# A change to a kernel

A Trainium2 kernel in raw Bass. Each change is traced through the code before it is run; then its result is given, and at the end why.

## The inputs

From the reference program:

~~~python
D_MODEL = 1024
BATCH = 1
SEQ = 1024
DEPTH = 1
D_MIX = D_MODEL
D_HGRN = D_MIX // 2
D_CONV = D_MIX - D_HGRN
HGRN_HEAD_DIM = 128
HGRN_HEADS = D_HGRN // HGRN_HEAD_DIM
CHUNK = 64
CONV_WIDTH = 31
CONV_PAD = CONV_WIDTH // 2
N_IN = 5 * D_HGRN + 2 * D_CONV
PEER_HEADS = 8
PEER_KEYS = 128
PEER_EXPERTS = PEER_KEYS * PEER_KEYS
PEER_TOPK = 16
PEER_DKEY = 256
PEER_HALF = PEER_DKEY // 2
PEER_BLOCK = 128
EPS = 1e-6
kernel_name = 'hgrn2_conformer_peer_hybrid_encoder'
_drawn_inputs = setup_inputs
def setup_inputs(seed: int = 0) -> dict:
    key = jax.random.key(seed)
    ks = jax.random.split(key, 24)
    nrm = jax.random.normal
    f32 = jnp.float32
    Dm = D_MODEL
    return {
        'x': nrm(ks[0], (BATCH, SEQ, Dm), f32),
        'c': nrm(ks[1], (BATCH, Dm), f32),
        'ada_w': nrm(ks[2], (DEPTH, Dm, 6 * Dm), f32) * (0.5 * Dm ** -0.5),
        'ada_b': nrm(ks[3], (DEPTH, 6 * Dm), f32) * 0.02,
        'norm_mix_g': 1.0 + 0.05 * nrm(ks[4], (DEPTH, Dm), f32),
        'w_in': nrm(ks[5], (DEPTH, Dm, N_IN), f32) * Dm ** -0.5,
        'lb_gamma_fwd': 0.1 * nrm(ks[6], (DEPTH + 1, D_HGRN), f32),
        'lb_gamma_bwd': 0.1 * nrm(ks[7], (DEPTH + 1, D_HGRN), f32),
        'hgrn_norm_g': 1.0 + 0.05 * nrm(ks[8], (DEPTH, D_HGRN), f32),
        'conv_w': nrm(ks[9], (DEPTH, CONV_WIDTH, D_CONV), f32) * CONV_WIDTH ** -0.5,
        'conv_b': 0.02 * nrm(ks[10], (DEPTH, D_CONV), f32),
        'conv_ln_g': 1.0 + 0.05 * nrm(ks[11], (DEPTH, D_CONV), f32),
        'conv_ln_b': 0.02 * nrm(ks[12], (DEPTH, D_CONV), f32),
        'w_out': nrm(ks[13], (DEPTH, D_MIX, Dm), f32) * D_MIX ** -0.5,
        'norm_ffn_g': 1.0 + 0.05 * nrm(ks[14], (DEPTH, Dm), f32),
        'peer_wq': nrm(ks[15], (DEPTH, Dm, PEER_HEADS * PEER_DKEY), f32) * Dm ** -0.5,
        'peer_keys1': nrm(ks[16], (DEPTH, PEER_KEYS, PEER_HALF), f32) * PEER_HALF ** -0.5,
        'peer_keys2': nrm(ks[17], (DEPTH, PEER_KEYS, PEER_HALF), f32) * PEER_HALF ** -0.5,
        'peer_u': nrm(ks[18], (DEPTH, PEER_EXPERTS, Dm), f32) * Dm ** -0.5,
        'peer_v': nrm(ks[19], (DEPTH, PEER_EXPERTS, Dm), f32),
        'final_ada_w': nrm(ks[20], (Dm, 2 * Dm), f32) * (0.5 * Dm ** -0.5),
        'final_ada_b': 0.02 * nrm(ks[21], (2 * Dm,), f32),
        'final_norm_g': 1.0 + 0.05 * nrm(ks[22], (Dm,), f32),
    }
def setup_inputs(seed=0):
    import zlib
    import numpy as np
    out = dict(_drawn_inputs(seed))
    spreads = {}
    factors = {'norm_mix_g': 2.798,
     'lb_gamma_fwd': 8.0,
     'lb_gamma_bwd': 8.0,
     'hgrn_norm_g': 3.813,
     'conv_b': 16.163,
     'conv_ln_g': 11.946,
     'conv_ln_b': 29.683,
     'norm_ffn_g': 3.073}
    for name, (base, spread) in spreads.items():
        noise = np.random.default_rng([zlib.crc32(name.encode()), seed]).standard_normal(out[name].shape)
        drawn = base * np.exp(spread * noise) if base else spread * noise
        out[name] = __import__('jax').numpy.asarray(drawn.astype(out[name].dtype))
    for name, factor in factors.items():
        out[name] = (out[name] * factor).astype(out[name].dtype)
    return out
~~~

## The kernel

This version passes the check below. Parts that the changes do not touch are left out, as marked.

~~~python
from contextlib import ExitStack
import numpy as np
import concourse.bass as bass
from concourse import mybir
F32 = mybir.dt.float32
BF16 = mybir.dt.bfloat16
F32R = mybir.dt.float32r
U32 = mybir.dt.uint32
I32 = mybir.dt.int32
ALU = mybir.AluOpType
ACT = mybir.ActivationFunctionType
AX = mybir.AxisListType
P = 128
T = 1024
D = 1024
DC = D // P
HALF = 512
HEADS = 4
CHUNK = 64
NCH = T // CHUNK
CONV_W = 31
PAD = CONV_W // 2
CONV_C = 4
# ... lines 24 to 33 left out
NB = T // P
# ... lines 35 to 44 left out
KB = 1024
BASE = 16512
R0 = BASE
F0 = BASE + 128 * KB
C0 = F0 + 72 * KB
# ... lines 50 to 54 left out
def constants(nc, m, io, sem):
    dma = sem("cols_in")
    with nc.Block() as block:
# ... lines 58 to 63 left out
        def _(pool):
            pool.memset(m.ones[:, :], 1.0)
            pool.memset(m.ident[:, :], 0.0)
# ... lines 67 to 70 left out
            pool.affine_select(out=m.ident[:, :], in_=m.ident[:, :], compare_op=ALU.not_equal, fill=1.0,
# ... lines 72 to 80 left out
            pool.tensor_copy(m.turn[:, :], m.ident[:, :])
            pool.drain()
def step1(nc, m, io, sem):
    at = m.at
    x = at("s1_x", [P, DC, T], F32, F0)
    ada = at("s1_ada", [P, 2, DC, D], F32, R0 + 64 * KB)
    acc = at("s1_acc", [P, 2, D], F32, F0 + 62 * KB)
    sq = at("s1_sq", [P, 2, T], F32, F0 + 32 * KB)
    r = at("s1_r", [P, T], F32, F0 + 48 * KB)
    raw = at("s1_raw", [P, 2, T], F32, F0 + 40 * KB)
    LO_POOL = 3
    lbt = at("s1_lbt", [P, 8, HEADS], F32, F0 + 61 * KB)
    col = m.col
    ctx = ExitStack()
    with ctx:
        ps_mod = ctx.enter_context(nc.psum_tensor("s1_mod", [P, 2 * DC], F32))
        ps_ss = ctx.enter_context(nc.psum_tensor("s1_ss", [P, T], F32))
# ... lines 98 to 105 left out
        def _(sp):
            for k in range(DC):
                sp.dma_start(x[:, k, :], io["xT"][k]).then_inc(x_in[k], 16)
            for n in range(4):
                v, ks = n // 2, slice(n % 2 * 4, n % 2 * 4 + 4)
# ... lines 111 to 115 left out
        def _(act):
# ... lines 117 to 127 left out
            for n in range(2):
                act.wait_ge(w_in[n], 16)
                act.activation(m.w_hi[n][:, :, :].rearrange("p k m -> p (k m)"), raw[:, n, :], ACT.Copy)\
                    .then_inc(w_rounded, 1)
            for k in range(DC):
                act.wait_ge(y_ready, k + 1)
                act.activation(m.hn_hi[:, k, :], x[:, k, :], ACT.Copy).then_inc(hi_ready, 1)
        @block.gpsimd
        def _(pool):
            pool.wait_ge(r_ready, 1)
            for k in range(DC):
                pool.tensor_tensor(x[:, k, :], x[:, k, :], r[:, :], ALU.mult).then_inc(xn_ready, 1)
# ... lines 140 to 147 left out
        def _(pe):
            for k in range(DC):
                pe.wait_ge(sq_ready, k + 1)
                for h in range(2):
                    mm = pe.matmul(ps_ss[:, h * HALF:(h + 1) * HALF], m.ones[:, :],
                                   sq[:, k % 2, h * HALF:(h + 1) * HALF], start=(k == 0), stop=(k == DC - 1))
                mm.then_inc(sq_used, 1)
# ... lines 155 to 163 left out
        def _(dve):
            def accumulate(v):
                for k in range(DC):
                    if k % 4 == 0:
                        dve.wait_ge(ada_in[2 * v + k // 4], 16)
                    if k == 0:
                        dve.tensor_scalar(acc[:, v, :], ada[:, v, k, :], m.cact[:, k:k + 1], None, ALU.mult)
                    else:
                        dve.scalar_tensor_tensor(acc[:, v, :], ada[:, v, k, :], m.cact[:, k:k + 1], acc[:, v, :],
                                                 ALU.mult, ALU.add)
# ... lines 174 to 186 left out
            dve.tensor_scalar(r[:, :], ps_ss[:, :], 1.0 / D, EPS, ALU.mult, ALU.add)
# ... lines 188 to 191 left out
            for d in range(2):
                dve.tensor_tensor(lbt[:, d, :], lbt[:, 4 + 2 * d, :], lbt[:, 5 + 2 * d, :], ALU.add)
# ... lines 194 to 196 left out
            for d in range(2):
                dve.tensor_tensor(m.lb[:, d, :], lbt[:, 4 + 2 * d, :], lbt[:, 2 + d, :], ALU.mult)
            dve.drain()
            dve.tensor_scalar(m.omlb[:, :, :], m.lb[:, :, :], -1.0, 1.0, ALU.mult, ALU.add)
            dve.wait_ge(mod_ready, 1)
            dve.tensor_tensor(m.mods[:, 0:2, :], ps_mod[:, :].rearrange("p (v k) -> p v k", v=2),
                              col("mod_b")[:, 0:2 * DC].rearrange("p (v k) -> p v k", v=2), ALU.add)
            dve.drain()
            dve.scalar_tensor_tensor(m.mods[:, 1, :], m.mods[:, 1, :], 1.0, col("g_mix"), ALU.add, ALU.mult)
# ... lines 206 to 209 left out
            for k in range(DC):
                dve.wait_ge(xn_ready, k + 1)
                dve.tensor_scalar(x[:, k, :], x[:, k, :], m.mods[:, 1, k:k + 1],
                                  m.mods[:, 0, k:k + 1], ALU.mult, ALU.add).then_inc(y_ready, 1)
                if 2 <= k < DC - LO_POOL + 2:
                    remainder(k - 2)
class Weights:
# ... lines 217 to 229 left out
    def round(self, act, pair, s):
        act.wait_ge(self.arrived[s], pair * 16 + 16)
        act.wait_ge(self.used, pair * 2 + s + 1)
        act.activation(self.hi[s][:, :, :], self.raw[s][:, :, :], ACT.Copy).then_inc(self.rounded, 1)
# ... lines 234 to 239 left out
def project(pe, out, w_hi, w_lo, x_hi, x_lo, ks=range(DC)):
    for k in ks:
        for h in range(2):
            c = slice(h * HALF, (h + 1) * HALF)
            pe.matmul(out[:, c], w_hi[:, k, :], x_hi[:, k, c], start=(k == 0), stop=False)
            pe.matmul(out[:, c], w_hi[:, k, :], x_lo[:, k, c], start=False, stop=False)
        for h in range(2):
            c = slice(h * HALF, (h + 1) * HALF)
            mm = pe.matmul(out[:, c], w_lo[:, k, :], x_hi[:, k, c], start=False, stop=(k == DC - 1))
    return mm
def head_inputs(m):
    h, W = Mem(), 4 * KB
    h.low = [m.at(f"head_low{d}", [P, T], F32, F0 + W * d) for d in range(2)]
    h.kk = [m.at(f"head_k{d}", [P, T], F32, F0 + W * (2 + d)) for d in range(2)]
    h.q, h.vT = (m.at(f"head_{n}", [P, T], F32, F0 + W * k) for n, k in (("q", 4), ("vT", 5)))
    return h
def step2(nc, m, io, sem):
    at, col = m.at, m.col
    A_SLOTS, A_PER = 3, 12
    head0 = m.head
    f = F0 + 28 * KB
# ... lines 261 to 267 left out
    e = R0 + 80 * KB
# ... lines 269 to 273 left out
    with ctx:
        w = Weights(m, sem, "s2w", f + 30 * KB)
        ps = [ctx.enter_context(nc.psum_tensor(f"s2_ps{s}", [P, T], F32)) for s in range(2)]
        ps_mu = ctx.enter_context(nc.psum_tensor("s2_mu", [P, T], F32))
        ps_var = ctx.enter_context(nc.psum_tensor("s2_var", [P, T], F32))
# ... lines 279 to 306 left out
        def _(act):
# ... lines 308 to 311 left out
            def scale_rows(c, items):
                for i in items:
                    if i == 0:
                        act.activation(ccol[:, :], m.cact[:, bass.ds(c * 2, 2)], ACT.Copy)
# ... lines 316 to 318 left out
                    act.activation(prod[:, i % 2, :], ada[:, i % A_SLOTS, :], ACT.Copy,
                                   scale=ccol[:, i // 6:i // 6 + 1])
                    act.drain().then_inc(prod_ready, 1)
                    act.sem_inc(ada_used, 1)
            def take(n):
                act.wait_ge(w.used, H0 + n + 3)
                src = ps[n % 2][:, :]
                if n < 2:
                    act.activation(head0.low[n][:, :], src, ACT.Sigmoid)
                    act.activation(head0.kk[n][:, :], src, ACT.Sigmoid, scale=-1.0)
                elif n == 2:
                    act.activation(head0.q[:, :], src, ACT.Silu)
                else:
                    act.activation(head0.vT[:, :], src, ACT.Copy)
# ... lines 333 to 359 left out
            for c in range(CONV_C):
                act.wait_ge(xr, c + 1)
                lg, lb = COL["ln_g"][0] + c, COL["ln_b"][0] + c
                act.activation(acc[:, c, :], acc[:, c, :], ACT.Silu, scale=m.cols[:, lg:lg + 1],
# ... lines 364 to 368 left out
        def _(pool):
# ... lines 370 to 373 left out
            def add_rows(c, items):
                for i in items:
# ... lines 376 to 378 left out
                    pool.tensor_tensor(vec[:, i % 6, :], vec[:, i % 6, :], prod[:, i % 2, :], ALU.add)\
# ... lines 380 to 390 left out
        def _(pe):
# ... lines 392 to 408 left out
            for c in range(CONV_C):
                pe.wait_ge(conv_done, c + 1)
                for h in range(2):
                    mm = pe.matmul(ps_mu[:, h * HALF:(h + 1) * HALF], m.ones[:, :],
                                   acc[:, c, h * HALF:(h + 1) * HALF], start=(c == 0), stop=(c == CONV_C - 1))
            mm.then_inc(mu_ready, 1)
            for c in range(CONV_C):
                pe.wait_ge(sq_ready, c + 1)
                for h in range(2):
                    mm = pe.matmul(ps_var[:, h * HALF:(h + 1) * HALF], m.ones[:, :],
                                   sq[c % 2][:, h * HALF:(h + 1) * HALF], start=(c == 0), stop=(c == CONV_C - 1))
                mm.then_inc(sq_used, 1)
            pe.drain().then_inc(var_ready, 1)
            pe.wait_ge(vec_ready, 1)
            for v in range(6):
                for c in range(DC):
                    mm = pe.matmul(ps_mu[:, v * DC + c:v * DC + c + 1], vec[:, v, c * P:(c + 1) * P], m.ones[:, 0:1],
# ... lines 426 to 428 left out
        def _(dve):
# ... lines 430 to 433 left out
            with dve.Fori(0, CONV_C) as c:
# ... lines 435 to 438 left out
                dve.tensor_tensor(hp[:, PAD:PAD + T], ps[1][:, :], sig[:, :], ALU.mult).then_inc(glu_done, 1)
                dve.drain()
                dve.tensor_scalar(work[:, :], hp[:, 0:T], tap[:, 0:1], tap[:, CONV_W:CONV_W + 1], ALU.mult, ALU.add)
                for k in range(1, CONV_W):
                    dve.drain()
                    dst = work[:, :] if k < CONV_W - 1 else acc[:, bass.ds(c, 1), :].rearrange("p a t -> p (a t)")
                    dve.scalar_tensor_tensor(dst, hp[:, k:k + T], tap[:, k:k + 1], work[:, :], ALU.mult, ALU.add)
                dve.drain().then_inc(conv_done, 1)
            dve.wait_ge(mu_ready, 1)
            for c in range(CONV_C):
                dve.scalar_tensor_tensor(acc[:, c, :], ps_mu[:, :], -1.0 / DCONV, acc[:, c, :], ALU.mult, ALU.add)
                dve.drain().then_inc(d_ready, 1)
            dve.wait_ge(var_ready, 1)
            dve.tensor_scalar(r[:, :], ps_var[:, :], 1.0 / DCONV, EPS, ALU.mult, ALU.add)
# ... lines 453 to 455 left out
            for c in range(CONV_C):
                dve.tensor_tensor(acc[:, c, :], acc[:, c, :], r[:, :], ALU.mult).then_inc(xr, 1)
            dve.wait_ge(mod_ready, 1)
            dve.tensor_tensor(m.mods[:, 2:8, :], ps_mu[:, 0:6 * DC].rearrange("p (v k) -> p v k", v=6),
                              col("mod_b")[:, 2 * DC:].rearrange("p (v k) -> p v k", v=6), ALU.add)
            dve.drain()
            for v, g in ((4, "g_ffn"), (7, "g_fin")):
                dve.scalar_tensor_tensor(m.mods[:, v, :], m.mods[:, v, :], 1.0, col(g), ALU.add, ALU.mult)
            dve.drain()
def step3(nc, m, io, sem):
    at = m.at
    W = 4 * KB
    f = [F0 + n * W for n in range(18)]
    low, kk, q, vT = m.head.low, m.head.kk, m.head.q, m.head.vT
    vtok = at("s3_vtok", [P, NB, P], F32, f[7])
# ... lines 471 to 475 left out
    e = R0 + 80 * KB
    state = [at(f"s3_state{d}", [P, NCH, P], F32, e + 8 * KB * d) for d in range(2)]
    st = [at(f"s3_st{d}", [P, NB, P], F32, e + 16 * KB + W * d) for d in range(2)]
    kt = [at(f"s3_kt{d}", [P, NB, P], F32, e + 24 * KB + W * d) for d in range(2)]
# ... lines 480 to 484 left out
    with ctx:
        w = Weights(m, sem, "s3w", e + 33 * KB)
        ps = [ctx.enter_context(nc.psum_tensor(f"s3_ps{s}", [P, T], F32)) for s in range(2)]
        po = ctx.enter_context(nc.psum_tensor("s3_po", [P, T], F32))
        pm = [ctx.enter_context(nc.psum_tensor(f"s3_pm{s}", [P, HALF], F32)) for s in range(2)]
# ... lines 490 to 506 left out
        def allowed(quad, d):
            t0 = quad // 2 * CHUNK + (quad % 2 * 32 if d == 0 else 0)
            t1 = quad // 2 * CHUNK + (CHUNK if d == 0 else quad % 2 * 32 + 32)
            return slice(32 * quad, 32 * quad + 32), t0, t1
# ... lines 511 to 514 left out
        FROM_DRAM = [HEADS + c for c in range(CONV_C)] + list(range(HEADS - 1))
        raw = [x[:, :, :].rearrange("p k m -> p (k m)") for x in w.raw]
        def tile_of(kind, h):
            return HEAD_TILES.index((kind, h)) - MADE
        @block.sync
        def _(sp):
# ... lines 521 to 525 left out
            for i, k in enumerate(FROM_DRAM):
# ... lines 527 to 534 left out
        def _(pool):
# ... lines 536 to 545 left out
            for i, k in enumerate(FROM_DRAM + [HEADS - 1]):
# ... lines 547 to 550 left out
        def _(pe):
            def project_part(kind, h, ks):
                n = tile_of(kind, h)
# ... lines 554 to 557 left out
                mm = project(pe, ps[n % 2], w.hi[n % 2], w.lo[n % 2], m.hn_hi, m.hn_lo, ks)
                if DC - 1 in ks:
                    mm.then_inc(w.used, 1)
            def project_tiles(h, *kinds):
                for kind in kinds:
                    project_part(kind, h, range(DC))
            def recurrence(h):
                count = [0, 0]
                def batch(i, make):
# ... lines 567 to 570 left out
                    for j in range(4):
                        mm = make(pm[b][:, j * P:(j + 1) * P], j)
                    mm.then_inc(pm_ready[b], 1)
# ... lines 574 to 577 left out
                for b in range(NB):
                    mm = pe.transpose(po[:, b * P:(b + 1) * P], vT[:, b * P:(b + 1) * P], m.ident[:, :])
                mm.then_inc(v_turned, 1)
                for d in range(2):
                    pe.wait_ge(ku_ready[d], h + 1)
                    for half in range(2):
                        batch(half, lambda out, j: pe.transpose(
                            out, ku[d][:, (4 * half + j) * P:(4 * half + j + 1) * P], m.ident[:, :]))
                for d in range(2):
                    pe.wait_ge(factors[d], h + 1)
                    for half in range(2):
                        def scores(out, j):
                            c = (4 * half + j) * P
                            for quad in range(4):
                                rows, t0, t1 = allowed(quad, d)
                                mm = pe.matmul(out[rows, t0:t1], kr[d][:, c + 32 * quad:c + 32 * quad + 32],
                                               qr[d][:, c + t0:c + t1], start=True, stop=True)
                            return mm
# ... lines 596 to 599 left out
                for part in range(4):
                    for odd in range(2):
                        def products(out, j):
                            d = j // 2
                            n, c = place(part, d, odd, j % 2)
                            rows = slice(odd * CHUNK, (odd + 1) * CHUNK)
# ... lines 606 to 610 left out
                for b in range(NB):
                    c = slice(b * P, (b + 1) * P)
                    pe.matmul(po[:, c], vtok[:, b, :], st[0][:, b, :], start=True, stop=False)
                    pe.matmul(po[:, c], vtok[:, b, :], st[1][:, b, :], start=False, stop=False)
                    for n in (2 * b, 2 * b + 1):
                        t = slice(n * CHUNK, (n + 1) * CHUNK)
                        pe.matmul(po[:, t], state[0][:, n, :], qe[0][:, t], start=False, stop=False)
                        mm = pe.matmul(po[:, t], state[1][:, NCH - 1 - n, :], qe[1][:, t], start=False, stop=(n % 2 == 1))
                mm.then_inc(o_ready, 1)
            def sums(h):
                pe.wait_ge(sq_ready, h + 1)
                for b in range(2):
                    pe.matmul(pm[b][:, :], m.ones[:, :], sq[:, b * HALF:(b + 1) * HALF],
# ... lines 624 to 637 left out
        def _(act):
# ... lines 639 to 641 left out
            def forget(h, d):
# ... lines 643 to 647 left out
                act.activation(kk[d][:, :], ps[n % 2][:, :], ACT.Sigmoid, scale=-1.0)
# ... lines 649 to 660 left out
            def value(h):
# ... lines 662 to 665 left out
                act.activation(vT[:, :], ps[n % 2][:, :], ACT.Copy)
# ... lines 667 to 678 left out
            def power(h, d):
# ... lines 680 to 682 left out
                act.activation(kr[d][:, :], qr[d][:, :], ACT.Exp, scale=-1.0)
# ... lines 684 to 692 left out
            def logs(h):
                for d in range(2):
                    act.activation(low[d][:, :], low[d][:, :], ACT.Ln, scale=m.omlb[:, d, h:h + 1],
# ... lines 696 to 702 left out
            for h in range(HEADS):
# ... lines 704 to 709 left out
                act.activation(vtok[:, :, :], po[:, :].rearrange("p (b v) -> p b v", b=NB), ACT.Copy)
# ... lines 711 to 713 left out
                for d in range(2):
                    for half in range(2):
                        act.wait_ge(pm_ready[half], 9 * h + d + 1)
                        act.activation(kt[d][:, 4 * half:4 * half + 4, :],
                                       pm[half][:, :].rearrange("p (b v) -> p b v", b=4), ACT.Copy)
# ... lines 719 to 727 left out
                if not nxt:
                    act.wait_ge(w.used, NT + 2)
                    for i, k in enumerate(FROM_DRAM):
                        act.wait_ge(w.arrived[i % 2], 16 * (NT // 2 + i // 2 + 2))
                        act.activation(m.hn_hi[:, k, :], raw[i % 2], ACT.Copy).then_inc(mix_hi, 1)
# ... lines 733 to 743 left out
            act.activation(m.hn_hi[:, HEADS - 1, :], o[:, :], ACT.Copy).then_inc(mix_hi, 1)
            act.wait_ge(stored, 16 * (HEADS - 1))
        @block.vector
        def _(dve):
            chunks = lambda ap: ap.rearrange("p (n c) -> p n c", c=CHUNK)
            def prepare(h):
                for d in range(2):
                    mid, last = (CHUNK // 2 - 1, CHUNK - 1) if d == 0 else (CHUNK // 2, 0)
                    dve.wait_ge(k_ready[d], h + 1)
                    dve.tensor_scalar(kk[d][:, :], kk[d][:, :], m.omlb[:, d, h:h + 1], None, ALU.mult)
# ... lines 754 to 758 left out
                    dve.tensor_tensor_scan(rev(qe[d][:, :], d), reset[:, :], rev(low[d][:, :], d), 0.0,
                                           ALU.mult, ALU.add)
# ... lines 761 to 766 left out
            def finish(h):
# ... lines 768 to 771 left out
                dve.tensor_tensor(o[:, :], o[:, :], r[:, :], ALU.mult)
                dve.drain()
                gain = COL["g_hgrn"][0] + h
                dve.scalar_tensor_tensor(o[:, :], o[:, :], m.cols[:, gain:gain + 1], g[:, :], ALU.mult, ALU.mult)
                dve.drain().then_inc(done, 1)
            prepare(0)
            for h in range(HEADS):
                dve.wait_ge(q_ready, h + 1)
                for d in range(2):
                    dve.wait_ge(ku_power[d], h + 1)
                    dve.tensor_tensor(ku[d][:, :], ku[d][:, :], kk[d][:, :], ALU.mult).then_inc(ku_ready[d], 1)
                    dve.wait_ge(powers[d], h + 1)
                    dve.tensor_tensor(kr[d][:, :], kr[d][:, :], kk[d][:, :], ALU.mult)
                    dve.tensor_tensor(qr[d][:, :], qr[d][:, :], q[:, :], ALU.mult)
                    dve.tensor_tensor(qe[d][:, :], qe[d][:, :], q[:, :], ALU.mult)
# ... lines 787 to 798 left out
                for part in range(4):
                    for odd in range(2):
                        dve.wait_ge(pm_ready[odd], 9 * h + 5 + part)
                    for j in range(4):
                        for d in range(2):
                            n = 4 * part + j
                            c = NCH - 1 - n if d else n
                            if n < NCH - 1:
                                slot = 2 * d + j // 2
                                dve.scalar_tensor_tensor(state[d][:, n + 1, :], state[d][:, n, :], dec[:, d, c:c + 1],
                                                         pm[c % 2][:, slot * P:(slot + 1) * P], ALU.mult, ALU.add)
# ... lines 810 to 819 left out
                for b in range(2):
                    dve.wait_ge(pm_ready[b], 9 * h + 9)
                    dve.tensor_scalar(r[:, b * HALF:(b + 1) * HALF], pm[b][:, :], 1.0 / P, EPS, ALU.mult, ALU.add)
                    dve.drain().then_inc(pm_used[b], 1)
            finish(HEADS - 1)
def step4(nc, m, io, sem):
    at = m.at
    h1 = at("s4_h1", [P, DC, T], F32, F0)
    x = at("s4_x", [P, 2, T], F32, F0 + 40 * KB)
    sq = at("s4_sq", [P, 2, T], F32, F0 + 56 * KB)
    r = at("s4_r", [P, T], F32, F0 + 64 * KB)
    ctx = ExitStack()
    with ctx:
        w = Weights(m, sem, "s4w", F0 + 48 * KB)
        ps = [ctx.enter_context(nc.psum_tensor(f"s4_ps{s}", [P, T], F32)) for s in range(2)]
        ps_ss = ctx.enter_context(nc.psum_tensor("s4_ss", [P, T], F32))
# ... lines 836 to 853 left out
        def _(act):
# ... lines 855 to 862 left out
            for k in range(DC):
                act.wait_ge(xn_ready, k + 1)
                act.activation(h1[:, k, :], h1[:, k, :], ACT.Identity, scale=m.mods[:, 4, k:k + 1],
                               bias=m.mods[:, 3, k:k + 1])
                act.drain()
                act.activation(m.hn_hi[:, k, :], h1[:, k, :], ACT.Copy).then_inc(y_hi, 1)
# ... lines 869 to 878 left out
        def _(pe):
            def sums(k):
                pe.wait_ge(sq_ready, k + 1)
                for h in range(2):
                    mm = pe.matmul(ps_ss[:, h * HALF:(h + 1) * HALF], m.ones[:, :],
                                   sq[:, k % 2, h * HALF:(h + 1) * HALF], start=(k == 0), stop=(k == DC - 1))
                mm.then_inc(sq_used, 1)
# ... lines 886 to 896 left out
        def _(dve):
            for k in range(DC):
                dve.wait_ge(w.used, k + 3)
                dve.wait_ge(x_in[k % 2], 16 * (k // 2 + 1))
                dve.scalar_tensor_tensor(h1[:, k, :], ps[k % 2][:, :], m.mods[:, 2, k:k + 1], x[:, k % 2, :],
                                         ALU.mult, ALU.add).then_inc(h1_ready, 1)
            dve.wait_ge(ss_ready, 1)
            dve.tensor_scalar(r[:, :], ps_ss[:, :], 1.0 / D, EPS, ALU.mult, ALU.add)
# ... lines 905 to 908 left out
            for k in range(DC):
                dve.tensor_tensor(h1[:, k, :], h1[:, k, :], r[:, :], ALU.mult).then_inc(xn_ready, 1)
# ... lines 911 to 913 left out
def step5(nc, m, io, sem):
    at = m.at
    q = [at(f"s5_q{s}", [P, T], F32, F0 + s * 4 * KB) for s in range(2)]
    sc = at("s5_sc", [P, 2, NB, KEYS], F32, F0 + 8 * KB)
    ctx = ExitStack()
    with ctx:
        w = Weights(m, sem, "s5w", F0 + 16 * KB)
        ps = [ctx.enter_context(nc.psum_tensor(f"s5_ps{s}", [P, T], F32)) for s in range(2)]
        pk = [ctx.enter_context(nc.psum_tensor(f"s5_pk{s}", [P, T], F32)) for s in range(2)]
# ... lines 923 to 935 left out
        def scores(pe, h, s):
            pe.wait_ge(q_ready, h * 2 + s + 3)
            pe.wait_ge(sc_taken, h * 2 + s + 1)
            for b in range(NB):
                mm = pe.matmul(pk[s][:, b * P:(b + 1) * P], q[s][:, b * P:(b + 1) * P], m.keysT[:, s, :],
                               start=True, stop=True)
            mm.then_inc(sc_made, 1)
# ... lines 943 to 955 left out
        def _(act):
            def query(h, s, again=True):
# ... lines 958 to 960 left out
                act.activation(q[s][:, :], ps[s][:, :], ACT.Copy).then_inc(q_ready, 1)
            def store(h, s):
                act.wait_ge(sc_taken, h * 2 + s + 3)
                act.dma_start(m.scores[:, :, bass.ds(h * 2 + s, 1), :].rearrange("b p c k -> p (b c) k"),
                              sc[:, s, :, :]).then_inc(stored[s], 16)
            query(0, 0, again=False)
            w.round(act, 1, 0)
            query(0, 1, again=False)
            w.round(act, 1, 1)
            store(0, 0)
            store(0, 1)
            with act.Fori(1, PH - 1) as h:
                query(h, 0)
                w.round(act, h + 1, 0)
                query(h, 1)
                w.round(act, h + 1, 1)
                store(h, 0)
                store(h, 1)
            for s in range(2):
                query(PH - 1, s)
            for s in range(2):
                store(PH - 1, s)
            for s in range(2):
                act.wait_ge(stored[s], 16 * PH)
        @block.vector
        def _(dve):
            dve.sem_inc(sc_taken, 2)
            for h in range(PH):
                for s in range(2):
                    dve.wait_ge(sc_made, h * 2 + s + 1)
                    if h:
                        dve.wait_ge(stored[s], h * 16)
                    dve.tensor_copy(sc[:, s, :, :], pk[s][:, :].rearrange("p (b k) -> p b k", b=NB))\
                       .then_inc(sc_taken, 1)
                dve.drain()
                for part in range(3):
                    m.picks.part(dve, h, part, sc[:, :, 0, :])
class Picks:
    def __init__(self, m, at):
        def buffer(name, shape, dt=F32):
            t = m.at(f"pk_{name}", shape, dt, self.end)
            self.end += -(-int(np.prod(shape[1:])) * 4 // 32) * 32
            return t
        self.end = at
        self.val = buffer("val", [P, 2 * PH, TOPK])
        self.key = buffer("key", [P, 2 * PH, TOPK], U32)
        self.rep = [buffer(f"rep{s}", [P, KEYS]) for s in range(2)]
        self.cand = buffer("cand", [P, TOPK, TOPK])
        self.cand2 = buffer("cand2", [P, TOPK, TOPK])
        self.best = buffer("best", [P, PH, TOPK])
        self.place = buffer("place", [P, PH, TOPK], U32)
    def part(self, dve, h, part, sc):
        (self.best8, self.next8, self.best_sums)[part](dve, h, sc)
    def best8(self, dve, h, sc):
        for n in (2 * h, 2 * h + 1):
            dve.max(out=self.val[:, n, 0:8], in_=sc[:, n % 2, :])
        dve.drain()
        for n in (2 * h, 2 * h + 1):
            dve.max_index(self.key[:, n, 0:8], self.val[:, n, 0:8], sc[:, n % 2, :])
            dve.match_replace(out=self.rep[n % 2][:, :], in_to_replace=self.val[:, n, 0:8], in_values=sc[:, n % 2, :],
                              imm_value=LOWEST)
        dve.drain()
    def next8(self, dve, h, sc):
        for n in (2 * h, 2 * h + 1):
            dve.max(out=self.val[:, n, 8:16], in_=self.rep[n % 2][:, :])
        dve.drain()
        for n in (2 * h, 2 * h + 1):
            dve.max_index(self.key[:, n, 8:16], self.val[:, n, 8:16], self.rep[n % 2][:, :])
        dve.tensor_tensor(self.cand[:, :, :], self.val[:, 2 * h, :].unsqueeze(2).broadcast_to([P, TOPK, TOPK]),
                          self.val[:, 2 * h + 1, :].unsqueeze(1).broadcast_to([P, TOPK, TOPK]), ALU.add)
        dve.drain()
    def best_sums(self, dve, h, sc):
        flat = [x[:, :, :].rearrange("p a b -> p (a b)") for x in (self.cand, self.cand2)]
        dve.max(out=self.best[:, h, 0:8], in_=flat[0])
        dve.drain()
        dve.max_index(self.place[:, h, 0:8], self.best[:, h, 0:8], flat[0])
        dve.match_replace(out=flat[1], in_to_replace=self.best[:, h, 0:8], in_values=flat[0], imm_value=LOWEST)
        dve.drain()
        dve.max(out=self.best[:, h, 8:16], in_=flat[1])
        dve.drain()
        dve.max_index(self.place[:, h, 8:16], self.best[:, h, 8:16], flat[1])
        dve.drain()
def step6(nc, m, io, sem):
# ... lines 1044 to 1049 stand in the diff
    eq = at("s6_eq", [P, P, TOPK], BF16, F0 + 56 * KB)
    ytok = at("s6_ytok", [P, D], F32, F0 + 60 * KB)
    end = m.picks.end
    def small(name, shape, dt=F32):
        nonlocal end
        t = at(f"s6_{name}", shape, dt, end)
        end += -(-int(np.prod(shape[1:])) * (2 if dt == BF16 else 4) // 32) * 32
        return t
    picks = m.picks
    key, best, place = picks.key, picks.best, picks.place
    keyf = small("keyf", [P, 2 * PH, TOPK], BF16)
    half = [small(f"half{s}", [P, P], U32) for s in range(2)]
    halff = [small(f"halff{s}", [P, P], BF16) for s in range(2)]
    count = small("count", [P, TOPK], BF16)
    found = small("found", [P, 2, P])
    norm = small("norm", [P, 2, PH])
    share = [small(f"share{s}", [P, P]) for s in range(3)]
# ... lines 1067 to 1072 stand in the diff
        ph = [ctx.enter_context(nc.psum_tensor(f"s6_ph{s}", [P, D], F32)) for s in range(2)]
# ... lines 1074 to 1080 stand in the diff
        h_made, gelu_done = sem("s6_h_made"), sem("s6_gelu_done")
        y_taken, y_turned, y_out = sem("s6_y_taken"), sem("s6_y_turned"), sem("s6_y_out")
        h1_in = sem("s6_h1_in")
        block = ctx.enter_context(nc.Block())
        def order():
            for j in range(P):
                yield "u", 0, j
            for b in range(NB - 1):
                for j in range(AHEAD):
                    yield "u", b + 1, j
                for j in range(P):
                    if j + AHEAD < P:
                        yield "u", b + 1, j + AHEAD
                    yield "v", b, j
# ... lines 1095 to 1100 stand in the diff
                sp.wait_ge(sc_used, b)
                sp.dma_start(sc[:, :, :], m.scores[b]).then_inc(sc_in, 16)
            sp.wait_ge(h_made, NB)
            sp.dma_start(m.h1_back[:, :, :], m.h1.rearrange("k p t -> p k t")).then_inc(h1_in, 16)
# ... lines 1105 to 1115 stand in the diff
        @block.tensor
        def _(pe):
# ... lines 1118 to 1124 stand in the diff
                    mm = pe.matmul(ph[b % 2][:, d], m.hn_lo[:, k, t], m.turn[:, :], start=False, stop=True)
                mm.then_inc(h_made, 1)
            def turn_y(b):
                pe.wait_ge(y_taken, b + 1)
                if b:
                    pe.wait_ge(y_out, b)
# ... lines 1131 to 1166 stand in the diff
            weights = lambda b: share[b % 3][:, :].rearrange("p (h j) -> p h j", h=PH)
# ... lines 1168 to 1175 stand in the diff
                dve.tensor_copy(keyf[:, :, :], key[:, :, :])
                dve.drain().then_inc(ex_in, 1)
                for s in range(2):
                    dve.tensor_copy(halff[s][:, :], half[s][:, :])
                dve.drain()
            def ranked_key(s, part):
                if part == 0:
                    dve.tensor_tensor(eq[:, :, :], halff[s][:, :].unsqueeze(2).broadcast_to([P, P, TOPK]),
                                      count[:, :].unsqueeze(1).broadcast_to([P, P, TOPK]), ALU.is_equal)
                elif part == 1:
                    ranked = keyf[:, :, :].rearrange("p (h s) a -> p h s a", s=2)[:, :, s, :].unsqueeze(2)
                    dve.tensor_tensor(eq4, eq4, ranked.broadcast_to([P, PH, TOPK, TOPK]), ALU.mult)
                else:
                    dve.tensor_reduce(found[:, s, :], eq[:, :, :], AX.X, ALU.add)
                dve.drain()
            def rows(b):
                dve.scalar_tensor_tensor(row[b % 3][:, :], found[:, 0, :], float(KEYS), found[:, 1, :],
                                         ALU.mult, ALU.add).then_inc(row_ready, 1)
            def normalise(b):
                dve.wait_ge(ex_out, b + 1)
                dve.tensor_reduce(norm[:, 0, :], weights(b), AX.X, ALU.add)
                dve.drain()
                dve.reciprocal(norm[:, 1, :], norm[:, 0, :])
                dve.drain()
                dve.tensor_tensor(weights(b), weights(b), norm[:, 1, :].unsqueeze(2).broadcast_to([P, PH, TOPK]), ALU.mult)
                dve.drain()
            def ranking(b, x):
                if x < 3 * PH:
                    if x == 0:
                        dve.wait_ge(sc_in, 16 * b)
                    picks.part(dve, x // 3, x % 3, sc[:, x // 3 * 2:x // 3 * 2 + 2, :])
                elif x == 24:
                    dve.drain().then_inc(sc_used, 1)
                    places(b)
                elif x < 31:
                    ranked_key((x - 25) // 3, (x - 25) % 3)
                else:
                    rows(b)
                    normalise(b)
            def take_u(b, j):
                n = number["u", b, j]
                dve.wait_ge(landed[n % SLOTS], 16 * (n // SLOTS + 1))
                if j == 0:
# ... lines 1219 to 1242 stand in the diff
                ranking(0, x)
            for j in range(P):
# ... lines 1245 to 1260 stand in the diff
    sq = at("s8_sq", [P, 2, T], F32, R0 + 32 * KB)
    r = at("s8_r", [P, T], F32, R0 + 40 * KB)
    ctx = ExitStack()
    with ctx:
        ps_ss = ctx.enter_context(nc.psum_tensor("s8_ss", [P, T], F32))
        h2_ready, sq_ready, sq_used, ss_ready, inv, root, xn_ready, done, stored = (
            sem(f"s8_{n}") for n in ("h2", "sqr", "squ", "ss", "inv", "root", "xn", "done", "st"))
        block = ctx.enter_context(nc.Block())
        @block.sync
        def _(sp):
            for k in range(DC):
                sp.wait_ge(done, k + 1)
                sp.dma_start(io["out"][k], y[:, k, :]).then_inc(stored, 16)
            sp.wait_ge(stored, 16 * DC)
        @block.scalar
        def _(act):
            for k in range(DC):
                act.wait_ge(h2_ready, k + 1)
                if k >= 2:
                    act.wait_ge(sq_used, k - 1)
                act.activation(sq[:, k % 2, :], y[:, k, :], ACT.Square).then_inc(sq_ready, 1)
            act.wait_ge(inv, 1)
            act.activation(r[:, :], r[:, :], ACT.Sqrt).then_inc(root, 1)
            for k in range(DC):
                act.wait_ge(xn_ready, k + 1)
                act.activation(y[:, k, :], y[:, k, :], ACT.Identity, scale=m.mods[:, 7, k:k + 1],
                               bias=m.mods[:, 6, k:k + 1]).then_inc(done, 1)
        @block.tensor
        def _(pe):
            for k in range(DC):
                pe.wait_ge(sq_ready, k + 1)
                for h in range(2):
                    mm = pe.matmul(ps_ss[:, h * HALF:(h + 1) * HALF], m.ones[:, :],
                                   sq[:, k % 2, h * HALF:(h + 1) * HALF], start=(k == 0), stop=(k == DC - 1))
                mm.then_inc(sq_used, 1)
            pe.drain().then_inc(ss_ready, 1)
        @block.vector
        def _(dve):
            for k in range(DC):
                dve.scalar_tensor_tensor(y[:, k, :], y[:, k, :], m.mods[:, 5, k:k + 1], h1[:, k, :], ALU.mult,
                                         ALU.add).then_inc(h2_ready, 1)
            dve.wait_ge(ss_ready, 1)
            dve.tensor_scalar(r[:, :], ps_ss[:, :], 1.0 / D, EPS, ALU.mult, ALU.add)
            dve.drain()
            dve.reciprocal(r[:, :], r[:, :]).then_inc(inv, 1)
            dve.wait_ge(root, 1)
            for k in range(DC):
                dve.tensor_tensor(y[:, k, :], y[:, k, :], r[:, :], ALU.mult).then_inc(xn_ready, 1)
STEPS = (step1, step2, step3, step4, step5, step6, step8)
def encoder_layer(nc, io, out, steps=7, scratch="Internal"):
    m = Mem()
    m.at = lambda name, shape, dt, off: nc.alloc_sbuf_tensor_at(name, shape, dt, offset=off)
    m.arena = nc.alloc_sbuf_tensor("arena", [P, (C0 + CB - BASE) // 4], F32)
    free = C0
    def constant(name, shape, dt=F32):
        nonlocal free
        t = m.at(name, shape, dt, free)
        free += -(-int(np.prod(shape[1:])) * 4 // 32) * 32
        assert free <= C0 + CB
        return t
    m.cols = constant("cols", [P, NCOL])
    m.ident = constant("ident", [P, P])
    m.ones = constant("ones", [P, P])
    m.iota = constant("iota", [P, KEYS])
    m.mask = constant("mask", [P, 2, P], I32)
    m.keysT = constant("keysT", [P, 2, KEYS])
    m.mods = constant("mods", [P, 8, DC])
    m.cact = constant("cact", [P, DC])
    m.turn = constant("turn", [P, P], F32R)
    m.lb = constant("lb", [P, 2, HEADS])
    m.omlb = constant("omlb", [P, 2, HEADS])
    m.hn_hi = m.at("hn_hi", [P, DC, T], F32R, R0)
    m.hn_lo = m.at("hn_lo", [P, DC, T], F32R, R0 + 32 * KB)
    m.w_hi = [m.at(f"w_hi{s}", [P, DC, P], F32R, R0 + 64 * KB + s * 8 * KB) for s in range(2)]
    m.w_lo = [m.at(f"w_lo{s}", [P, DC, P], F32R, R0 + 68 * KB + s * 8 * KB) for s in range(2)]
    m.head = head_inputs(m)
    m.picks = Picks(m, R0 + 112 * KB)
    m.h1_back = m.at("h1_back", [P, DC, T], F32, R0)
    m.y = m.at("y", [P, DC, T], F32, F0)
    m.col = lambda name: m.cols[:, COL[name][0]:COL[name][1]]
    dram = lambda name, shape: nc.dram_tensor(name, shape, F32, kind=scratch).ap()
    m.mix = dram("s_mix", [2 * HEADS, P, T])
    m.h1 = dram("s_h1", [DC, P, T])
    m.scores = dram("s_scores", [NB, P, 2 * PH, KEYS])
    for n, step in enumerate((constants,) + STEPS[:steps]):
        sems = []
        def sem(name):
            sems.append(nc.alloc_semaphore(name))
            return sems[-1]
# ... lines 1350 to 1352 left out
def kernel(**inputs):
# ... lines 1354 to 1357 left out
    io = {k: nc.dram_tensor(f"in_{k}", v.shape, mybir.dt.from_np(v.dtype), kind="ExternalInput").ap()
          for k, v in arrays.items()}
    out = nc.dram_tensor("out_T", (DC, P, T), F32, kind="ExternalOutput").ap()
# ... lines 1361 to 1364 left out
def layouts(inputs):
# ... lines 1366 to 1371 left out
    order = [x for c in range(CONV_C) for x in (cg + c, ca + c)]
    first = {"ff": ff, "fb": fb, "q": q, "v": i, "g": g}
    order += [first[kind] + h for kind, h in HEAD_TILES]
# ... lines 1375 to 1381 left out
    out = {
# ... lines 1383 to 1385 left out
        "w_in": w[order],
# ... lines 1387 to 1393 left out
~~~

## The check

Each version is built for the chip and then run in the instruction-level simulator with its race detector on. The run must end, and the outputs must be finite and agree with the reference within bounds. A version can fail by a data race, a semaphore race, a deadlock, NaN or inf, wrong values, a read of memory that it has not written, or a refusal by the build. The simulator fills memory that was never written with NaN and refuses most reads of bytes that still belong to an earlier tile.

## Change 1, to the kernel above

~~~diff
--- before.py
+++ after.py
@@ -1044,6 +1044,7 @@
     at = m.at
     SLOTS = 16
     AHEAD = 2
+    DIAGS = 4
     slot = ([at(f"s6_slot{s}", [P, D], F32, R0 + 64 * KB + 4 * KB * s) for s in range(12)]
             + [at(f"s6_slot{s}", [P, D], F32, F0 + 32 * KB + 4 * KB * (s - 12)) for s in range(12, SLOTS)])
     sc = at("s6_sc", [P, 2 * PH, KEYS], F32, F0 + 48 * KB)
@@ -1067,6 +1068,7 @@
     row = [small(f"row{s}", [P, P], U32) for s in range(3)]
     dot = [small(f"dot{s}", [P, P]) for s in range(2)]
     coef = [small(f"coef{s}", [P, P]) for s in range(2)]
+    diag = [at(f"s6_diag{s}", [P, P], F32, F0 + 64 * KB + s * P * 4) for s in range(DIAGS)]
     assert end <= R0 + 128 * KB
     ctx = ExitStack()
     with ctx:
@@ -1074,7 +1076,8 @@
         py = ctx.enter_context(nc.psum_tensor("s6_py", [P, D], F32))
         pt = ctx.enter_context(nc.psum_tensor("s6_pt", [P, DC, P], F32))
         landed = [sem(f"s6_landed{s}") for s in range(SLOTS)]
-        slot_used = sem("s6_slot_used")
+        u_used, v_used = sem("s6_u_used"), sem("s6_v_used")
+        coef_ready, diag_ready = sem("s6_coef_ready"), sem("s6_diag_ready")
         row_ready, share_ready = sem("s6_row_ready"), sem("s6_share_ready")
         sc_in, sc_used = sem("s6_sc_in"), sem("s6_sc_used")
         ex_in, ex_out = sem("s6_ex_in"), sem("s6_ex_out")
@@ -1095,6 +1098,7 @@
             for j in range(P):
                 yield "v", NB - 1, j
         number = {what: n for n, what in enumerate(order())}
+        rank = lambda b, j: b * P + j
         @block.sync
         def _(sp):
             for b in range(1, NB):
@@ -1105,11 +1109,13 @@
             sp.wait_ge(h1_in, 16)
         @block.gpsimd
         def _(pool):
-            for n, (kind, b, j) in enumerate(order()):
+            wanted = list(order())
+            for n, (kind, b, j) in enumerate(wanted):
                 if j == 0:
                     pool.wait_ge(row_ready, b + 1)
                 if n >= SLOTS:
-                    pool.wait_ge(slot_used, n - SLOTS + 1)
+                    old_kind, old_b, old_j = wanted[n - SLOTS]
+                    pool.wait_ge(u_used if old_kind == "u" else v_used, rank(old_b, old_j) + 1)
                 pool.indirect_dma_start(out=slot[n % SLOTS][:, :], out_offset=None, in_=io[kind],
                                         in_offset=bass.IndirectOffsetOnAxis(ap=row[b % 3][:, j:j + 1], axis=0))\
                     .then_inc(landed[n % SLOTS], 16)
@@ -1118,7 +1124,7 @@
             def turn_h(b):
                 t = slice(b * P, (b + 1) * P)
                 if b >= 2:
-                    pe.wait_ge(slot_used, number["u", b - 2, P - 1] + 1)
+                    pe.wait_ge(u_used, rank(b - 2, P - 1) + 1)
                 for k in range(DC):
                     d = slice(k * P, (k + 1) * P)
                     pe.matmul(ph[b % 2][:, d], m.hn_hi[:, k, t], m.turn[:, :], start=True, stop=False)
@@ -1131,36 +1137,63 @@
                 for k in range(DC):
                     mm = pe.transpose(pt[:, k, :], ytok[:, k * P:(k + 1) * P], m.ident[:, :])
                 mm.then_inc(y_turned, 1)
+            def add_v(b, j):
+                n = number["v", b, j]
+                if j == 0 and b:
+                    pe.wait_ge(y_taken, b)
+                pe.wait_ge(landed[n % SLOTS], 16 * (n // SLOTS + 1))
+                pe.wait_ge(diag_ready, rank(b, j) + 1)
+                for h in range(2):
+                    c = slice(h * HALF, (h + 1) * HALF)
+                    mm = pe.matmul(py[:, c], diag[j % DIAGS][:, :], slot[n % SLOTS][:, c], start=(j == 0), stop=(j == P - 1))
+                mm.then_inc(v_used, 1)
             turn_h(0)
             turn_h(1)
             for b in range(NB):
-                if b + 2 < NB:
-                    turn_h(b + 2)
-                turn_y(b)
+                for j in range(P):
+                    add_v(b, j)
+                    if j == 8 and b:
+                        turn_y(b - 1)
+                    if j == 16 and b + 2 < NB:
+                        turn_h(b + 2)
+            turn_y(NB - 1)
         @block.scalar
         def _(act):
             def softmax(b):
                 act.wait_ge(ex_in, b + 1)
                 act.activation(share[b % 3][:, :], share[b % 3][:, :], ACT.Exp).then_inc(ex_out, 1)
             def gelu(b):
-                act.wait_ge(slot_used, number["u", b, P - 1] + 1)
+                act.wait_ge(u_used, rank(b, P - 1) + 1)
                 act.activation(dot[b % 2][:, :], dot[b % 2][:, :], ACT.Gelu).then_inc(gelu_done, 1)
+            def diagonal(b, j):
+                if j == 0:
+                    act.wait_ge(coef_ready, b + 1)
+                if rank(b, j) >= DIAGS:
+                    act.wait_ge(v_used, rank(b, j) - DIAGS + 1)
+                act.activation(diag[j % DIAGS][:, :], m.ident[:, :], ACT.Copy, scale=coef[b % 2][:, j:j + 1])\
+                    .then_inc(diag_ready, 1)
             def take_y(b):
-                act.wait_ge(slot_used, number["v", b, P - 1] + 1)
+                act.wait_ge(v_used, rank(b, P - 1) + 1)
                 if b:
                     act.wait_ge(y_turned, b)
                 act.activation(ytok[:, :], py[:, :], ACT.Copy).then_inc(y_taken, 1)
+            def place_y(b):
                 act.wait_ge(y_turned, b + 1)
                 act.activation(m.y[:, :, b * P:(b + 1) * P], pt[:, :, :], ACT.Copy).then_inc(y_out, 1)
             softmax(0)
             softmax(1)
             gelu(0)
             for b in range(NB):
-                if b + 2 < NB:
-                    softmax(b + 2)
+                for j in range(P):
+                    diagonal(b, j)
+                    if j == 16 and b:
+                        place_y(b - 1)
+                    if b + 2 < NB and j == 100:
+                        softmax(b + 2)
                 if b + 1 < NB:
                     gelu(b + 1)
                 take_y(b)
+            place_y(NB - 1)
             act.wait_ge(y_out, NB)
         @block.vector
         def _(dve):
@@ -1168,8 +1201,6 @@
             eq4 = eq[:, :, :].rearrange("p (h j) a -> p h j a", h=PH)
             def places(b):
                 flat = place[:, :, :].rearrange("p h j -> p (h j)")
-                if b >= 3:
-                    dve.wait_ge(slot_used, number["v", b - 3, P - 1] + 1)
                 dve.tensor_tensor(weights(b), best[:, :, :], best[:, :, 0:1].broadcast_to([P, PH, TOPK]), ALU.subtract)
                 dve.tensor_scalar(half[0][:, :], flat, 4, None, ALU.logical_shift_right)
                 dve.tensor_scalar(half[1][:, :], flat, 15, None, ALU.bitwise_and)
@@ -1219,24 +1250,12 @@
                     dve.wait_ge(h_made, b + 1)
                 s = slot[n % SLOTS][:, :]
                 dve.scalar_tensor_tensor(s, s, 1.0, ph[b % 2][:, :], ALU.mult, ALU.mult,
-                                         accum_out=dot[b % 2][:, j:j + 1]).then_inc(slot_used, 1)
-            def take_v(b, j):
-                n = number["v", b, j]
-                c = coef[b % 2]
-                if j == 0:
-                    dve.wait_ge(gelu_done, b + 1)
-                    dve.tensor_tensor(c[:, :], dot[b % 2][:, :], share[b % 3][:, :], ALU.mult)
-                    dve.drain()
-                    if b:
-                        dve.wait_ge(y_taken, b)
-                dve.wait_ge(landed[n % SLOTS], 16 * (n // SLOTS + 1))
-                s = slot[n % SLOTS][:, :]
-                if j == 0:
-                    dve.tensor_scalar(py[:, :], s, c[:, 0:1], None, ALU.mult).then_inc(slot_used, 1)
-                else:
-                    dve.wait_ge(slot_used, number["v", b, j - 1] + 1)
-                    dve.scalar_tensor_tensor(py[:, :], s, c[:, j:j + 1], py[:, :], ALU.mult, ALU.add)\
-                       .then_inc(slot_used, 1)
+                                         accum_out=dot[b % 2][:, j:j + 1]).then_inc(u_used, 1)
+            def coefficients(b):
+                dve.wait_ge(gelu_done, b + 1)
+                if b >= 2:
+                    dve.wait_ge(diag_ready, rank(b - 2, P - 1) + 1)
+                dve.tensor_tensor(coef[b % 2][:, :], dot[b % 2][:, :], share[b % 3][:, :], ALU.mult).then_inc(coef_ready, 1)
             dve.tensor_copy(count[:, :], m.iota[:, 0:TOPK])
             dve.drain()
             for x in range(24, 32):
@@ -1245,16 +1264,14 @@
                 take_u(0, j)
                 if j % 3 == 0 and j // 3 < 32:
                     ranking(1, j // 3)
-            for b in range(NB):
-                if b + 1 < NB:
-                    for j in range(AHEAD):
-                        take_u(b + 1, j)
+            for b in range(NB - 1):
                 for j in range(P):
-                    if b + 1 < NB and j + AHEAD < P:
-                        take_u(b + 1, j + AHEAD)
-                    take_v(b, j)
+                    take_u(b + 1, j)
+                    if j == AHEAD:
+                        coefficients(b)
                     if b + 2 < NB and j % 3 == 0 and j // 3 < 32:
                         ranking(b + 2, j // 3)
+            coefficients(NB - 1)
 def step8(nc, m, io, sem):
     at, y = m.at, m.y
     h1 = m.h1_back
~~~

### Trace

1. The hunks in order.
 - `DIAGS = 4`.
 - `diag[s]`, four F32 `[P, P]` tiles at `F0 + 64 * KB`.
 - `slot_used` is replaced by `u_used` and `v_used`; `coef_ready` and `diag_ready` are new.
 - `rank(b, j) = b * P + j`.
 - The pool waits on the semaphore of the old user of the slot.
 - `turn_h` waits on `u_used`; the new `add_v` accumulates in `py` on PE; `turn_y(b - 1)` and `turn_h(b + 2)` move inside the j loop.
 - ACT gains `diagonal`; `take_y` is split from `place_y`; `softmax(b + 2)` moves to j = 100.
 - The wait in `places` is removed.
 - `take_v` becomes `coefficients`, and the DVE loop is reshaped.

2. Space. `m.y` takes F0+0..32 KB, slots 12..15 take 32..48, `sc` 48..56, `eq` (128·16·2 bytes) 56..60, `ytok` 60..64. `diag` takes 4·512 = 2048 bytes, 64..66, and C0 begins at F0+72 KB. `diag` does not move `end`. PSUM: `ph` twice, `py` and `pt` at 4 KB each make 16 KB, all eight banks, as before.

3. Operands and arithmetic. `pe.matmul(py[:, c], diag, slot[:, c])` has a 128x128 F32 stationary operand and 512 F32 moving columns, one bank of output. The product is diag.T @ slot, so row p is coef[p]·slot[p]. GPSIMD touches no PSUM. `m.ident` comes from `constants`, and 0·coef is 0 for finite coef. Every partition of a slot lands before use, so zero products meet finite values. ACT Copy with a `[P,1]` scale has the form that step2 already uses.

4. Does the accumulation survive interleaving? `start=(j == 0)` is given once per half, and each half of `py` is its own bank. `turn_y` writes `pt` and `turn_h` writes `ph`, other banks. The Trainium skill's PSUM page confines a `first_mm` clear to the 2 KiB bank of its output, so the 128-term sums keep their bits.

5. Are slots reused safely? For n = 16 the old entry is u(0,0): wait `u_used >= 1`. In the interleaved part, v(b,96) has v(b,88) sixteen entries earlier, and u(b+1,98) has u(b+1,90). `u_used` is raised only by DVE in rank order 0..1023, `v_used` only by PE in the same kind of order. Both users wait for `landed[n % SLOTS]` first, so the next +16 on that semaphore follows the earlier wait. No increment can meet the wrong wait.

6. `diag` ring. At rank 4 ACT waits `v_used >= 1`, so the reader of rank 0 has finished; at rank 1023 it waits for 1020, which covers rank 1019. `j % 4` equals rank % 4 because 128 divides by 4. PE waits `diag_ready >= rank + 1`. The increment on `mm` belongs to the second half, and the TensorE page says matmuls complete in program order, so it covers both reads of the tile.

7. `coef`. `coefficients(b)` writes `coef[b % 2]`; for b = 2 it waits `diag_ready >= 128`, the last diagonal of block 0. ACT waits `coef_ready >= b + 1`. `dot[b % 2]` is read after `gelu_done >= b + 1`, and `gelu(b)` waits for `u_used` up to (b,127). `take_u(b + 1)` writes the other half before that. `dot[(b + 1) % 2]` had its reader, `coefficients(b - 1)`, a whole block earlier on DVE, with the many drains of `ranking` between.

8. The wait removed from `places` protected `share[b % 3]` and `row[b % 3]`. For `share`: `places(b + 2)` runs in DVE loop b at j = 72 and replaces the tile of block b-1. Its only late reader is `coefficients(b - 1)`, on DVE in loop b-1 with many drains between.

9. `row`. Can `rows(b + 2)`, at j = 93 of loop b, overwrite a tile that the gathers of v(b-1) still read? DVE has just waited for u(b+1,93) to land. Before issuing that gather the pool issued v(b,90), which waited for `v_used` to cover v(b,82). PE raised that after waiting for v(b-1,127) to land and using it. The chain gather done, PE, pool, gather, DVE holds transitively. For b = 0 the tile is `row[2]`, with no earlier reader.

10. Deadlock at the moved softmax. At j = 93 DVE stops in `normalise(b + 2)` for `ex_out >= b + 3`. ACT gives that after `diagonal(b, 100)`, which needs `v_used` to cover v(b,96). DVE has used u(b+1,93), so the pool can issue up to u(b+1,101), whose old entry is u(b+1,93), and v(b,99) behind it. v(b,96) therefore lands, `diag` 96 is made, and ACT reaches the softmax. `ex_in` was raised at j = 72. The margin is three rows, enough.

11. Deadlock at the block edge. `coefficients(b)` at j = 2 waits for `gelu(b)`, which follows `diagonal(b - 1, 127)` and so v(b-1,123). The pool issues all v(b-1) before u(b+1,0). Counting v(b-1,127) as N, u(b+1,2) is N+3 and its old entry N-13 is u(b,122), used; u(b+1,1) needs v(b-1,119), which PE reaches without DVE. `coefficients(b - 1)` was given long before. The edge opens.

12. The y path. PE at (b,0) waits `y_taken >= b`; `take_y(b - 1)` waits for v(b-1,127) and precedes `diagonal(b, 0)` on ACT. `turn_y(b - 1)` after (b,8) needs `y_out >= b - 1`, given at ACT's j = 16 of block b-1. `place_y(b - 1)` after diagonal 16 needs only PE's j = 8, whose diagonals exist. `take_y(b)` waits `y_turned >= b` before it overwrites `ytok`. The last `turn_y(7)` and `place_y(7)` follow the loops.

13. The h path. `take_u(2,0)` in loop 1 needs `h_made >= 3`, from PE's j = 16 of block 0, dependent on `coefficients(0)` in DVE loop 0. `turn_h(b + 2)` waits for all of u(b), so DVE has left that `ph` half. `turn_h(7)` runs in block 5, `h_made` reaches 8, and the h1 reload into R0 follows the last read of `hn_hi`.

14. Every suspicion has closed. The riskiest access is the overwrite of `row[(b + 2) % 3]` without its old wait; it is closed by `pool.wait_ge(u_used if old_kind == "u" else v_used, rank(old_b, old_j) + 1)` followed by DVE's `landed` wait. The second is the three-row margin at j = 93 against 100, which holds. The forecast is that the run ends with matching outputs.

Verdict before the run: it passes the check (chance of passing: 88 in 100).

### Result

The version passed the check. It also gave the right result on a Trainium2 chip.

## Why change 1 passed

A near version read memory that it had not written, or went out of bounds:

~~~text
RuntimeError: Attempt to read data for sbuf tensor s6_diag3_5404 (id: 135) accessed memory that's potentially conflicting with
  - y_81 (line 1328, 
~~~

From that version to this one:

~~~diff
--- before.py
+++ after.py
@@ -1069,5 +1069,6 @@
     dot = [small(f"dot{s}", [P, P]) for s in range(2)]
     coef = [small(f"coef{s}", [P, P]) for s in range(2)]
-    diag = [small(f"diag{s}", [P, P]) for s in range(DIAGS)]
+    diag = [at(f"s6_diag{s}", [P, P], F32, F0 + 64 * KB + s * P * 4) for s in range(DIAGS)]
+    assert end <= R0 + 128 * KB
     ctx = ExitStack()
     with ctx:
~~~

The easiest place to break was where the four diagonals sit. The Picks buffers start at `R0 + 112 * KB` and take 6,144 bytes per partition (with 8 heads, as the reference gives). The `small` tiles through `coef` take 8,288, so `end` stands 14,432 bytes into a 16,384-byte window and 1,952 remain.

Four F32 diagonals need 2,048. Allocated by `small`, as in the near version, the last one runs 96 bytes past `R0 + 128 * KB`. That address is `F0`, the start of `m.y`. `place_y` writes y while diagonals are still being made and read, and the message names exactly this pair, `s6_diag3` and `y`. The near version also lacked the `assert` that would have stopped its build.

Here `at(f"s6_diag{s}", [P, P], F32, F0 + 64 * KB + s * P * 4)` puts them in 64 to 66 KB after `F0`. That is behind `ytok` (60 to 64 KB) and below `C0` at 72 KB, so no live tile shares the bytes. The deciding rule is the code's own address arithmetic: tiles placed by hand must not overlap while both are live. The orderings through `v_used`, `diag_ready` and `coef_ready` hold as well.

The trace in hindsight. Step 2 decided it: it places `diag` at 64 to 66 KB, between `ytok` and C0, and sees that it "does not move `end`". It did not add up the `small` region, which has only 1,952 bytes left, so it never showed why that address was needed. Step 14 ranked the `row` overwrite as riskiest, while the near run broke on placement. The pass agrees with steps 9 to 11: the removed `places` wait, the three-row softmax margin and the block edge all held in the simulator, and the chip run gave the right result.

To carry over. When a change adds tiles to a hand-addressed SBUF region, add the bytes already used up to the next live tile's base; here 2,048 bytes did not fit in the 1,952 left, so the tiles needed an address elsewhere that is free for their whole life.
